# A change to a kernel

A Trainium2 kernel in Tile. Each change is traced through the code before it is run; then its result is given, and at the end why.

## The inputs

From the reference program:

~~~python
D_MODEL = 2048
BATCH = 1
SEQ = 512
DEPTH = 1
CHUNK = 64
Q_BLOCK = 128
D_SSM = D_MODEL // 2
SSD_HEADDIM = 64
SSD_HEADS = D_SSM // SSD_HEADDIM
SSD_GROUPS = 2
SSD_STATE = 128
SSD_CONV = 4
SSD_CONV_DIM = D_SSM + 2 * SSD_GROUPS * SSD_STATE
MLA_V = 128
MLA_HEADS = (D_MODEL - D_SSM) // MLA_V
MLA_NOPE = 128
MLA_ROPE = 64
MLA_Q_RANK = 512
MLA_KV_RANK = 256
ROPE_THETA = 10000.0
D_IN_PROJ = D_SSM + SSD_CONV_DIM + SSD_HEADS + MLA_Q_RANK + MLA_KV_RANK + MLA_ROPE
D_FF = 5632
FFN_CONV = 3
PLE_DIM = 256
NORM_EPS = 1e-6
kernel_name = "hybrid_ssd_mla_convffn_ple_block"
~~~

The reference program's inputs, by name, type and shape:

~~~text
x: float32 [1, 512, 2048]
p: float32 [1, 1, 512, 256]
positions: int32 [1, 512]
mix_norm_w: float32 [1, 2048]
w_in: float32 [1, 2048, 3408]
conv_w: float32 [1, 4, 1536]
conv_b: float32 [1, 1536]
dt_bias: float32 [1, 16]
a_log: float32 [1, 16]
d_skip: float32 [1, 16]
ssd_norm_w: float32 [1, 1024]
q_a_norm_w: float32 [1, 512]
w_q_b: float32 [1, 512, 1536]
kv_a_norm_w: float32 [1, 256]
w_kv_b: float32 [1, 256, 2048]
w_out: float32 [1, 2048, 2048]
ffn_norm_w: float32 [1, 2048]
w_ffn_up: float32 [1, 2048, 11264]
ffn_conv_w: float32 [1, 3, 11264]
ffn_conv_b: float32 [1, 11264]
w_ffn_down: float32 [1, 5632, 2048]
ple_norm_w: float32 [1, 2048]
w_ple_gate: float32 [1, 2048, 2048]
b_ple_gate: float32 [1, 2048]
w_ple_proj: float32 [1, 256, 2048]
ple_post_norm_w: float32 [1, 2048]
final_norm_w: float32 [2048]
~~~

## The kernel

This version passes the check below.

~~~python
import math
from contextlib import ExitStack
import concourse.bass as bass
import concourse.tile as tile
from concourse import mybir
from concourse._compat import with_exitstack
F32 = mybir.dt.float32
F32R = mybir.dt.float32r
I32 = mybir.dt.int32
AF = mybir.ActivationFunctionType
ALU = mybir.AluOpType
AX = mybir.AxisListType
P = 128
S = 512
NT = S // P
DM = 2048
KT = DM // P
D_SSM = 1024
NH = 16
HD = 64
CH = 64
NST = 128
QR = 512
KVR = 256
MH = 8
NOPE = 128
ROPE = 64
VD = 128
DFF = 5632
PLE = 256
EPS = 1e-6
SCALE = 1.0 / math.sqrt(NOPE + ROPE)
BIG = 3.0e38
PI = 3.1415925
RND = 12582912.0
INV710 = 0.0014084508238220826
D710 = 6.0288706728107443e-05
INV2PI = 0.15915494309189535
C2A = 6.28125
C2B = 0.0019350051879882812
C2C = 3.019915981956753e-07
_LAYOUT = [
    ("ident", 128), ("mixg", 16), ("ones", 128), ("mhalf", 4),
    ("strict", 128), ("tri", 128), ("minmask", 128), ("freq", 1), ("sgn", 1),
    ("ffng", 16), ("pleg", 16), ("qag", 4), ("kvag", 2), ("ssdg", 8),
    ("convw", 48), ("convb", 12), ("dskip", 8), ("dtb", 1), ("alog", 1),
    ("fcw", 264), ("fcb", 88),
]
_OFF = {}
_o = 0
for _n, _w in _LAYOUT:
    _OFF[_n] = (_o, _w)
    _o += _w
NCONST = _o
NEARLY = 128 + 16 + 128 + 4
@with_exitstack
def block_kernel(ctx, tc, ins, out, dbg=None, stop=None):
    nc = tc.nc
    PS = bass.MemoryType.PSUM
    x, p, positions, consts = ins["x"], ins["p"], ins["positions"], ins["consts"]
    w_in, w_q_b, w_kv_b, w_out = ins["w_in"], ins["w_q_b"], ins["w_kv_b"], ins["w_out"]
    w_up, w_down = ins["w_ffn_up"], ins["w_ffn_down"]
    w_gate, w_proj = ins["w_ple_gate"], ins["w_ple_proj"]
    cpool = ctx.enter_context(tc.tile_pool(name="cpool", bufs=1))
    small = ctx.enter_context(tc.tile_pool(name="small", bufs=1))
    wpool = ctx.enter_context(tc.tile_pool(name="wpool", bufs=1))
    spool = ctx.enter_context(tc.tile_pool(name="spool", bufs=64))
    dpool = ctx.enter_context(tc.tile_pool(name="dpool", bufs=1, space=bass.MemoryType.DRAM))
    psum = ctx.enter_context(tc.tile_pool(name="psum", bufs=8, space=PS))
    cnt = [0]
    def nm(s):
        cnt[0] += 1
        return f"{s}_{cnt[0]}"
    def slot(name, dt=F32):
        return spool.tile([P, 512], dt, tag="s", name=nm(name))
    def bank(name):
        return psum.tile([P, 512], F32, tag="ps", name=nm(name))
    def tiny(name, w=4, bufs=6):
        return small.tile([P, w], F32, tag=f"t{w}_{bufs}", name=nm(name), bufs=bufs)
    def D(name, ap):
        if dbg is not None:
            dbg(nc, name, ap)
    cst = cpool.tile([P, NCONST], F32, name="cst")
    nc.scalar.dma_start(cst[:, :NEARLY], consts[:, :NEARLY])
    def C(name, a=0, b=None):
        o, w = _OFF[name]
        return cst[:, o + a:o + (w if b is None else b)]
    ident = C("ident")
    ones = C("ones")
    onesr = cpool.tile([P, P], F32R, name="onesr")
    nc.vector.tensor_copy(onesr, ones)
    def shaped(t, shape):
        if len(shape) == 2:
            return t[:, :shape[0] * shape[1]].rearrange("p (a b) -> p a b", a=shape[0])
        return t[:, :shape[0]]
    def wload(src, shape):
        raw = wpool.tile([P, 1024], F32, tag="raw", name=nm("raw"), bufs=3)
        v = shaped(raw, shape)
        nc.sync.dma_start(v, src)
        return v
    def wparts(shape):
        hi = wpool.tile([P, 1024], F32R, tag="hi", name=nm("whi"), bufs=3)
        lo = wpool.tile([P, 1024], F32R, tag="lo", name=nm("wlo"), bufs=3)
        return shaped(hi, shape), shaped(lo, shape)
    def wsplit(src, shape):
        raw = wload(src, shape)
        hi, lo = wparts(shape)
        nc.scalar.copy(hi, raw)
        nc.vector.tensor_tensor(lo, raw, hi.bitcast(F32), ALU.subtract)
        return hi, lo
    def wunit(w, k0, nk, c0, ncol):
        return wsplit(w[k0 * P:(k0 + nk) * P, c0:c0 + ncol].rearrange("(k p) c -> p k c", p=P),
                      (nk, ncol))
    class Stream:
        def __init__(self, specs):
            self.specs, self.i = specs, 0
            self.nxt = wunit(*specs[0])
        def get(self):
            cur = self.nxt
            self.i += 1
            self.nxt = wunit(*self.specs[self.i]) if self.i < len(self.specs) else None
            return cur
    def acc3(ps, a, b, first, last):
        nc.tensor.matmul(ps, a[0], b[0], start=first, stop=False)
        nc.tensor.matmul(ps, a[0], b[1], start=False, stop=False)
        nc.tensor.matmul(ps, a[1], b[0], start=False, stop=last)
    def cols(w, k, m):
        return w[0][:, k, m * P:(m + 1) * P], w[1][:, k, m * P:(m + 1) * P]
    def split(src, name, new=None):
        hi = (new or slot)(name + "h", F32R)
        lo = (new or slot)(name + "l", F32R)
        nc.scalar.copy(hi, src)
        nc.vector.tensor_tensor(lo, src, hi.bitcast(F32), ALU.subtract)
        return hi, lo
    def split_gain(src, g, name):
        hi = slot(name + "h", F32R)
        lo = slot(name + "l", F32R)
        nc.scalar.activation(hi, src, AF.Copy, scale=g)
        nc.vector.scalar_tensor_tensor(lo, src, g, hi.bitcast(F32), ALU.mult, ALU.subtract)
        return hi, lo
    class SumSq:
        def __init__(self, name):
            self.name, self.n, self.acc = name, 0, None
        def add(self, src):
            sq = slot(self.name + "sq")
            nc.scalar.activation(sq, src, AF.Square)
            if self.n == 0:
                self.acc = sq
            else:
                nc.gpsimd.tensor_tensor(self.acc, self.acc, sq, ALU.add)
            self.n += 1
        def tok(self, dim):
            ps = bank(self.name + "ss")
            for t in range(NT):
                nc.tensor.matmul(ps[:, t:t + 1], self.acc[:, t * P:(t + 1) * P], ones[:, 0:1],
                                 start=True, stop=True)
            ms = tiny("ms")
            nc.vector.tensor_scalar(ms, ps[:, :NT], 1.0 / dim, EPS, ALU.mult, ALU.add)
            self.rt = tiny("rt")
            nc.gpsimd.tensor_tensor(self.rt, ms, C("mhalf"), ALU.pow)
            return self.rt
        def diag(self):
            hi = small.tile([P, NT], F32R, tag="rth", name=nm("rth"), bufs=2)
            lo = tiny("rtl")
            nc.vector.tensor_copy(hi, self.rt)
            nc.vector.tensor_tensor(lo, self.rt, hi.bitcast(F32), ALU.subtract)
            self.dg = []
            for v in (hi.bitcast(F32), lo):
                d = slot("dg", F32R)
                nc.vector.tensor_tensor(d.rearrange("p (t q) -> p t q", t=NT),
                                        ident.unsqueeze(1).to_broadcast([P, NT, P]),
                                        v.unsqueeze(2).to_broadcast([P, NT, P]), ALU.mult)
                self.dg.append(d)
        def bcast(self):
            pb = bank(self.name + "bc")
            for i in range(2):
                nc.tensor.matmul(pb, onesr, self.dg[i], start=i == 0, stop=i == 1)
            rb = slot(self.name + "rb")
            nc.scalar.copy(rb, pb)
            return rb
    def drive(main, filler):
        debt = 0.0
        for wait in main:
            debt += wait
            while debt > 0.0 and filler is not None:
                d = next(filler, None)
                if d is None:
                    filler = None
                else:
                    debt -= d
    xd = dpool.tile([KT, P, S], F32, name="xd")
    ph1 = ctx.enter_context(ExitStack())
    ext = ph1.enter_context(tc.tile_pool(name="ext1", bufs=1))
    def eslot(name, dt=F32):
        return ext.tile([P, 512], dt, tag="e", name=nm(name), bufs=8)
    xg = []
    n0 = SumSq("n0")
    idle = slot("idle", mybir.dt.bfloat16)
    nc.vector.memset(idle, 0.0)
    nc.scalar.activation(slot("idle")[:, :8], idle[:, :8], AF.Copy, scale=0.0)
    pwarm = bank("warm")
    for _ in range(8):
        nc.tensor.matmul(pwarm, idle[:, :P], idle, start=True, stop=True)
    psA = [bank(f"pa{m}") for m in range(7)]
    wA = []
    xr = [None]
    def prep_x(kt):
        if kt == 0:
            xr[0] = shaped(wpool.tile([P, 1024], F32, tag="raw", name=nm("raw"), bufs=3), (NT, 256))
            for i in range(2):
                nc.sync.dma_start(xr[0][:, :, i * P:(i + 1) * P],
                                  x[:, i * P:(i + 1) * P].rearrange("(t p) f -> p t f", p=P))
        elif kt % 2 == 0:
            xr[0] = wload(x[:, kt * P:(kt + 2) * P].rearrange("(t p) f -> p t f", p=P), (NT, 256))
        pt = bank("xt")
        for t in range(NT):
            nc.tensor.transpose(pt[:, t * P:(t + 1) * P], xr[0][:, t, (kt % 2) * P:(kt % 2 + 1) * P], ident)
        xg.append(split_gain(pt, C("mixg", kt, kt + 1), "xg"))
        xt = slot("xt")
        nc.vector.tensor_copy(xt, pt)
        nc.gpsimd.dma_start(xd[kt], xt)
        n0.add(xt)
    def prep_w(kt):
        raw = wload(w_in[kt * P:(kt + 1) * P, 2560:3408], (848,))
        hi, lo = wparts((848,))
        for a, b, o in (((0, 256, 16), (256, 832, 16)) if kt == 0 else ((0, 832, 16),)) + ((832, 848, -832),):
            nc.scalar.copy(hi[:, a:b], raw[:, a + o:b + o])
            nc.vector.tensor_tensor(lo[:, a:b], raw[:, a + o:b + o], hi[:, a:b].bitcast(F32), ALU.subtract)
        wA.append((hi, lo))
    lead = 3
    nx = nw = 0
    for kt in range(KT):
        while nx < min(KT, kt + 1 + min(lead, kt + 1)):
            prep_x(nx)
            nx += 1
        while nw < min(KT, kt + 2):
            prep_w(nw)
            nw += 1
        if kt == 3:
            nc.sync.dma_start(cst[:, NEARLY:], consts[:, NEARLY:])
        if kt == KT - 1:
            n0.tok(DM)
            n0.diag()
        hi, lo = wA[kt]
        for m in range(7):
            if kt == KT - 1 and m == 5:
                rb0 = n0.bcast()
            c0, c1 = m * P, min(848, (m + 1) * P)
            acc3(psA[m][:c1 - c0], (hi[:, c0:c1], lo[:, c0:c1]), xg[kt], kt == 0, kt == KT - 1)
    order = [4, 5, 0, 1, 2, 3] + [-4, -3, -2, -1]
    st = Stream([(w_in, u * 4, 4, 1024 + g * 256, 256) for g in order for u in range(4)])
    nq, nk = SumSq("nq"), SumSq("nk")
    qa, kva = [], []
    for m in range(6):
        t = slot("qa")
        nc.vector.tensor_tensor(t, psA[m], rb0, ALU.mult)
        (qa if m < 4 else kva).append(t)
        (nq if m < 4 else nk).add(t)
    kd = slot("kd")
    nc.vector.tensor_tensor(kd[:80], psA[6][:80], rb0[:80], ALU.mult)
    D("qa", qa[0])
    D("kd", kd[:80])
    def softplus_dt():
        dta = slot("dta")
        nc.gpsimd.memset(dta[:64], 0.0)
        xb = slot("xb")
        nc.vector.tensor_copy(xb[:16], kd[64:80])
        nc.vector.tensor_scalar(xb[:16], xb[:16], C("dtb")[:16], None, ALU.add)
        ax = slot("ax")
        nc.vector.scalar_tensor_tensor(ax[:16], xb[:16], -1.0, xb[:16], ALU.mult, ALU.max)
        ex = slot("ex")
        nc.scalar.activation(ex[:16], ax[:16], AF.Exp, scale=-1.0)
        ea = tiny("ea", 1)
        nc.scalar.activation(ea[:16], C("alog")[:16], AF.Exp)
        den = slot("den")
        nc.vector.tensor_scalar(den[:16], ex[:16], 2.0, None, ALU.add)
        nc.vector.reciprocal(den[:16], den[:16])
        nc.vector.tensor_tensor(ex[:16], ex[:16], den[:16], ALU.mult)
        nc.vector.tensor_tensor(den[:16], ex[:16], ex[:16], ALU.mult)
        pl = ax
        nc.vector.tensor_scalar(pl[:16], den[:16], 1.0 / 17, None, ALU.mult)
        for c in (15, 13, 11, 9, 7, 5, 3):
            nc.vector.scalar_tensor_tensor(pl[:16], pl[:16], 1.0 / c, den[:16], ALU.add, ALU.mult)
        nc.vector.scalar_tensor_tensor(pl[:16], pl[:16], 1.0, ex[:16], ALU.add, ALU.mult)
        nc.vector.tensor_scalar(xb[:16], xb[:16], 0.0, None, ALU.max)
        nc.vector.scalar_tensor_tensor(dta[:16], pl[:16], 2.0, xb[:16], ALU.mult, ALU.add)
        nc.vector.tensor_scalar(dta[32:48], dta[:16], ea[:16], -1.0, ALU.mult, ALU.mult)
        D("dta", dta[:64])
        return dta
    dta = softplus_dt()
    xs = ext.tile([P, 8, S], F32, tag="big", name="xs", bufs=1)
    bc = {}
    zt = [None] * 8
    conv_done = set()
    def conv_x(j, ps):
        u = slot("u")
        nc.vector.tensor_tensor(u, ps, rb0, ALU.mult)
        o = slot("cv")
        cw = C("convw", j * 4, j * 4 + 4)
        nc.scalar.activation(o, u, AF.Identity, scale=cw[:, 3:4], bias=C("convb", j, j + 1))
        for d in (1, 2, 3):
            nc.vector.scalar_tensor_tensor(o[:, d:], u[:, :S - d], cw[:, 3 - d:4 - d], o[:, d:],
                                           ALU.mult, ALU.add)
        if j < 8:
            dst = xs[:, j]
        else:
            dst = slot("bc")
            bc[j - 8] = dst
        nc.scalar.activation(dst, o, AF.Silu)
        conv_done.add(j)
    def in_proj_rest():
        for g in order:
            ps = [bank("pd"), bank("pd")]
            for u in range(4):
                w = st.get()
                for m in range(2):
                    for k in range(4):
                        acc3(ps[m], cols(w, k, m), xg[u * 4 + k], u == 0 and k == 0, u == 3 and k == 3)
                if u == 3:
                    for m in range(2):
                        if g >= 0:
                            conv_x(g * 2 + m, ps[m])
                        else:
                            j = (g + 4) * 2 + m
                            zt[j] = slot("z")
                            nc.vector.tensor_tensor(zt[j], ps[m], rb0, ALU.mult)
                yield 5.2
    def rope_tables():
        posi = slot("posi", I32)
        nc.sync.dma_start(posi, positions[0:1, :].to_broadcast([P, S]))
        ang = slot("ang")
        nc.vector.tensor_copy(ang, posi)
        nc.vector.tensor_scalar(ang, ang, C("freq"), None, ALU.mult)
        q1 = slot("q1")
        nc.vector.tensor_scalar(q1, ang, INV710, RND, ALU.mult, ALU.add)
        nc.vector.tensor_scalar(q1, q1, RND, None, ALU.subtract)
        q1h = slot("q1h", F32R)
        nc.vector.tensor_copy(q1h, q1)
        q1l = slot("q1l")
        nc.vector.tensor_tensor(q1l, q1, q1h.bitcast(F32), ALU.subtract)
        nc.vector.scalar_tensor_tensor(ang, q1h.bitcast(F32), -710.0, ang, ALU.mult, ALU.add)
        nc.vector.scalar_tensor_tensor(ang, q1l, -710.0, ang, ALU.mult, ALU.add)
        nc.vector.tensor_scalar(q1, q1, D710, None, ALU.mult)
        q3 = slot("q3")
        nc.vector.tensor_tensor(q3, ang, q1, ALU.add)
        nc.vector.tensor_scalar(q3, q3, INV2PI, RND, ALU.mult, ALU.add)
        nc.vector.tensor_scalar(q3, q3, RND, None, ALU.subtract)
        for cc in (C2A, C2B, C2C):
            nc.vector.scalar_tensor_tensor(ang, q3, -cc, ang, ALU.mult, ALU.add)
        nc.vector.tensor_tensor(ang, ang, q1, ALU.add)
        nc.vector.tensor_scalar(ang, ang, PI, -PI, ALU.min, ALU.max)
        sint, cost = slot("sint"), slot("cost")
        nc.scalar.activation(sint, ang, AF.Sin)
        nc.scalar.activation(cost, ang, AF.Sin, scale=0.5)
        nc.vector.tensor_tensor(cost, cost, cost, ALU.mult)
        nc.vector.tensor_scalar(cost, cost, -2.0, 1.0, ALU.mult, ALU.add)
        nc.vector.tensor_scalar(sint, sint, C("sgn"), None, ALU.mult)
        return sint, cost
    def rotate(dst, src, rows, co, si):
        tmp = slot("rt")
        for b0 in range(0, rows, 64):
            nc.vector.tensor_tensor(tmp[b0:b0 + 32], src[b0 + 32:b0 + 64], si[b0 + 32:b0 + 64], ALU.mult)
            nc.vector.tensor_tensor(tmp[b0 + 32:b0 + 64], src[b0:b0 + 32], si[b0:b0 + 32], ALU.mult)
        nc.vector.tensor_tensor(dst[:rows], src[:rows], co[:rows], ALU.mult)
        nc.vector.tensor_tensor(dst[:rows], dst[:rows], tmp[:rows], ALU.add)
    A = {}
    def mla_prep():
        yield 15.0
        nq.tok(QR)
        A["rk_t"] = nk.tok(KVR)
        yield 5.0
        nq.diag()
        nk.diag()
        yield 3.0
        A["rq"] = nq.bcast()
        A["rk"] = nk.bcast()
        yield 2.0
        sint, cost = rope_tables()
        yield 15.0
        kr = slot("kr")
        rotate(kr, kd, 64, cost, sint)
        nc.vector.tensor_copy(kr[64:128], kr[:64])
        A["kr"] = kr
        A["krh"], A["krl"] = split(kr, "kr")
        D("kr", kr)
        A["cosq"], A["sinq"] = slot("cosq"), slot("sinq")
        nc.vector.tensor_tensor(A["cosq"], cost, A["rq"], ALU.mult)
        nc.vector.tensor_tensor(A["sinq"], sint, A["rq"], ALU.mult)
        yield 7.0
    def mla_split():
        A["kg"] = [split_gain(kva[j], C("kvag", j, j + 1), "kg") for j in range(2)]
        yield 0.0
        A["qg"] = [split_gain(qa[j], C("qag", j, j + 1), "qg") for j in range(4)]
        yield 3.0
    dense = in_proj_rest()
    drive(mla_prep(), dense)
    while not conv_done.issuperset((8, 9, 10, 11, 0, 1, 2, 3)):
        next(dense)
    D("xs", xs[:, 0])
    D("b0", bc[0])
    dtt = small.tile([P, 4, 64], F32, name="dtt")
    cda = small.tile([P, 8, 16], F32, name="cda")
    dtt = small.tile([P, NT, 64], F32, name="dtt")
    cda = small.tile([P, NT, 16], F32, name="cda")
    adh = small.tile([P, NT, 16], F32R, name="adh")
    adl = small.tile([P, NT, 16], F32, name="adl")
    strictr = cpool.tile([P, P], F32R, name="strictr")
    def ssd_setup():
        yield 5.0
        pdt = bank("pdt")
        for q in range(NT):
            nc.tensor.transpose(pdt[:, q * 64:(q + 1) * 64], dta[:64, q * P:(q + 1) * P], ident[:64, :64])
        nc.vector.tensor_copy(dtt, pdt[:, :256].rearrange("p (q c) -> p q c", q=NT))
        nc.vector.tensor_copy(adh, dtt[:, :, 32:48])
        nc.vector.tensor_tensor(adl, dtt[:, :, 32:48], adh.bitcast(F32), ALU.subtract)
        nc.vector.tensor_copy(strictr, C("strict"))
        yield 3.0
        pcd = bank("pcd")
        for q in range(1, NT - 1):
            nc.tensor.matmul(pcd[:, q * 16:(q + 1) * 16], ones, dtt[:, q, 32:48], start=True, stop=True)
        nc.scalar.activation(cda[:, 1:NT - 1], pcd[:, 16:(NT - 1) * 16].rearrange("p (c h) -> p c h", h=16), AF.Exp)
    def h3(t, h=8):
        return t.rearrange("p (h d) -> p h d", h=h)
    def ssd_group(g):
        G = {}
        cb_, cc_ = bc[g], bc[2 + g]
        hst = [None]
        hs = slice(g * 8, g * 8 + 8)
        def seg_a(q):
            cs = slice(q * P, (q + 1) * P)
            v = G[q] = {}
            if q > 0:
                ab = v["ab"] = eslot("ab")
                nc.gpsimd.tensor_copy(h3(ab), dtt[:, q, 32 + g * 8:40 + g * 8].unsqueeze(2).to_broadcast([P, 8, HD]))
            v["rh"] = []
            for hh in range(2):
                for i, part in enumerate((adh.bitcast(F32), adl)):
                    t = eslot("rh", F32R)
                    h0 = g * 8 + hh * 4
                    eng = nc.vector if i == 0 else nc.gpsimd
                    eng.tensor_tensor(h3(t, 4), part[:, q, h0:h0 + 4].unsqueeze(2).to_broadcast([P, 4, P]),
                                      C("tri").unsqueeze(1).to_broadcast([P, 4, P]), ALU.mult)
                    v["rh"].append(t)
            px = bank("px")
            for j in range(4):
                nc.tensor.transpose(px[:, j * P:(j + 1) * P], xs[:, g * 4 + j, cs], ident)
            pb = bank("pb")
            nc.tensor.transpose(pb[:, :P], cb_[:, cs], ident)
            nc.tensor.matmul(pb[:, P:2 * P], cb_[:, cs], cc_[:, cs], start=True, stop=True)
            xdt = v["xdt"] = slot("xdt")
            nc.vector.tensor_tensor(h3(xdt), h3(px), dtt[:, q, hs].unsqueeze(2).to_broadcast([P, 8, HD]), ALU.mult)
            bt = v["bt"] = small.tile([P, P], F32, tag="bt", name=nm("bt"), bufs=2)
            nc.scalar.copy(bt, pb[:, :P])
            cbm = v["cbm"] = small.tile([P, P], F32, tag="cbm", name=nm("cbm"), bufs=2)
            nc.vector.tensor_tensor(cbm, pb[:, P:2 * P], C("tri"), ALU.mult)
        def seg_b(q):
            v = G[q]
            v["el"] = []
            if q < NT - 1:
                xdd = v["xdd"] = slot("xdd")
            for hh in range(2):
                pg = bank("pg")
                for i in range(2):
                    nc.tensor.matmul(pg, strictr, v["rh"][hh * 2 + i], start=i == 0, stop=i == 1)
                el = slot("el")
                nc.scalar.activation(el, pg, AF.Exp)
                if q < NT - 1:
                    hc = slice(hh * 256, hh * 256 + 256)
                    nc.vector.tensor_tensor(h3(xdd[:, hc], 4), h3(v["xdt"][:, hc], 4),
                                            h3(el, 4)[:, :, P - 1:P].to_broadcast([P, 4, HD]), ALU.mult)
                nc.vector.tensor_tensor(h3(el, 4), h3(el, 4), v["cbm"].unsqueeze(1).to_broadcast([P, 4, P]),
                                        ALU.mult)
                v["el"].append(el)
            if q > 0:
                pe = bank("pe")
                for j in range(4):
                    nc.tensor.matmul(pe[:, j * P:(j + 1) * P], v["ab"][:, j * P:(j + 1) * P], C("tri"),
                                     start=True, stop=True)
                ec = v["ec"] = slot("ec")
                nc.scalar.activation(ec, pe, AF.Exp)
        def seg_c(q):
            v = G[q]
            if q > 0:
                po = v["po"] = bank("po")
                for j in range(4):
                    nc.tensor.matmul(po[:, j * P:(j + 1) * P], hst[0][:, j * P:(j + 1) * P],
                                     cc_[:, q * P:(q + 1) * P], start=True, stop=True)
            if q < NT - 1:
                hn = slot("hst")
                if q > 0:
                    nc.vector.tensor_tensor(h3(hn), h3(hst[0]), cda[:, q, hs].unsqueeze(2).to_broadcast([P, 8, HD]),
                                            ALU.mult)
                pst = bank("pst")
                nc.tensor.matmul(pst, v["bt"], v["xdd"], start=True, stop=True)
                if q > 0:
                    nc.vector.tensor_tensor(hn, pst, hn, ALU.add)
                else:
                    nc.scalar.copy(hn, pst)
                hst[0] = hn
            py = v["py"] = bank("py")
            for h in range(8):
                nc.tensor.matmul(py[(h % 2) * 64:(h % 2) * 64 + 64, (h // 2) * P:(h // 2 + 1) * P],
                                 v["xdt"][:, h * HD:(h + 1) * HD], v["el"][h // 4][:, (h % 4) * P:(h % 4 + 1) * P],
                                 start=True, stop=True)
            xv = xs[:, g * 4:g * 4 + 4, q * P:(q + 1) * P]
            nc.gpsimd.tensor_tensor(xv, xv, C("dskip", g * 4, g * 4 + 4).unsqueeze(2).to_broadcast([P, 4, P]),
                                    ALU.mult)
            if q > 0:
                yt = slot("yt")
                nc.vector.tensor_tensor(yt, v["po"], v["ec"], ALU.mult)
                nc.vector.tensor_tensor(yt, py, yt, ALU.add)
                nc.gpsimd.tensor_tensor(xv, xv, h3(yt, 4), ALU.add)
            else:
                nc.vector.tensor_tensor(xv, h3(py, 4), xv, ALU.add)
            del G[q]
        seg_a(0)
        yield 4.0
        seg_b(0)
        yield 3.0
        for q in range(NT):
            if q < NT - 1:
                seg_a(q + 1)
            yield 4.0
            seg_c(q)
            if q < NT - 1:
                yield 1.5
                seg_b(q + 1)
                yield 3.0
    y_parts = {}
    def gate_norm(g):
        ny = SumSq("ny")
        js = range(g * 4, g * 4 + 4)
        for j in js:
            nc.scalar.activation(zt[j], zt[j], AF.Silu)
        for j in js:
            nc.vector.tensor_tensor(zt[j], zt[j], xs[:, j], ALU.mult)
            ny.add(zt[j])
        yield 2.0
        ny.tok(512)
        ny.diag()
        yield 4.0
        rb = ny.bcast()
        for j in js:
            nc.vector.tensor_tensor(zt[j], zt[j], rb, ALU.mult)
            y_parts[j] = split_gain(zt[j], C("ssdg", j, j + 1), "ys")
        yield 4.0
    drive(ssd_setup(), dense)
    for g in range(2):
        while not conv_done.issuperset(range(g * 4, g * 4 + 4)):
            next(dense)
        drive(ssd_group(g), dense)
    while zt[3] is None:
        next(dense)
    drive(gate_norm(0), dense)
    drive(mla_split(), dense)
    for _ in dense:
        pass
    D("y", xs[:, 0])
    D("y7", xs[:, 7])
    rq, rk, rk_t, kg, kr, krh, krl, cosq, sinq, qg = [
        A[n] for n in ("rq", "rk", "rk_t", "kg", "kr", "krh", "krl", "cosq", "sinq", "qg")]
    ym = [None]
    def mla_weights(hp):
        wq = []
        for u in range(2):
            raw = wload(w_q_b[u * 256:(u + 1) * 256, hp * 384:(hp + 1) * 384]
                        .rearrange("(k p) c -> p k c", p=P), (2, 384))
            hi, lo = wparts((2, 384))
            for a, b, w, o in ((0, 256, 128, 0), (256, 384, 64, 128)):
                for k in range(2):
                    rv = raw[:, k].rearrange("p (h c) -> p h c", h=2)[:, :, o:o + w]
                    hv = hi[:, k, a:b].rearrange("p (h c) -> p h c", h=2)
                    lv = lo[:, k, a:b].rearrange("p (h c) -> p h c", h=2)
                    nc.scalar.copy(hv, rv)
                    nc.vector.tensor_tensor(lv, rv, hv.bitcast(F32), ALU.subtract)
            wq.append((hi, lo))
        return wq
    def mla_pair(hp):
        qn, kn, kf, qf, qst = [], [], [], [], []
        wkv = wunit(w_kv_b, 0, 2, hp * 512, 512)
        for m in range(2):
            ps = bank("pk")
            for kt in range(2):
                acc3(ps, cols(wkv, kt, 2 * m), kg[kt], kt == 0, kt == 1)
            t = slot("kf")
            nc.vector.tensor_tensor(t, ps, rk, ALU.mult)
            kf.append(t)
            kn.append(split(t, "kn"))
        wq = mla_weights(hp)
        for m in range(3):
            ps = bank("pq")
            for kt in range(4):
                acc3(ps, cols(wq[kt // 2], kt % 2, m), qg[kt], kt == 0, kt == 3)
            t = slot("qf")
            if m < 2:
                nc.vector.tensor_tensor(t, ps, rq, ALU.mult)
            else:
                rotate(t, ps, 128, cosq, sinq)
            qf.append(t)
            if m < 2:
                qn.append(split(t, "qn"))
                continue
            for i in range(2):
                r, o = slice(i * 64, i * 64 + 64), slice(64 - i * 64, 128 - i * 64)
                st_ = slot("qs", F32R)
                nc.scalar.copy(st_[r], t[r])
                nc.vector.tensor_tensor(st_[o], t[r], st_[r].bitcast(F32), ALU.subtract)
                qst.append(st_)
        wv = [t.rearrange("p k (h c) -> p k h c", h=2)[:, :, :, P:] for t in wkv]
        vh, vl = eslot("vh", F32R), eslot("vl", F32R)
        v2 = eslot("v2", F32R)
        vf = eslot("vf")
        vp = []
        for t in range(NT):
            ps = bank("pv")[:, :256]
            for kt in range(2):
                acc3(ps, (kg[kt][0][:, t * P:(t + 1) * P], kg[kt][1][:, t * P:(t + 1) * P]),
                     (wv[0][:, kt], wv[1][:, kt]), kt == 0, kt == 1)
            rkt = rk_t[:, t:t + 1]
            if t < 3:
                hi, lo = (vh[:, t * 256:(t + 1) * 256], vl[:, t * 256:(t + 1) * 256]) if t < 2 \
                    else (v2[:, :256], v2[:, 256:])
                nc.scalar.activation(hi, ps, AF.Copy, scale=rkt)
                nc.vector.scalar_tensor_tensor(lo, ps, rkt, hi.bitcast(F32), ALU.mult, ALU.subtract)
                vp.append((hi, lo))
            else:
                nc.scalar.activation(vf[:, :256], ps, AF.Copy, scale=rkt)
                vp.append(vf[:, :256])
        if hp == 0:
            D("qn", qf[0])
            D("qr", qf[2])
            D("kn", kf[0])
            D("v3", vp[3])
        yield 5.0
        prob = {}
        def scores(i):
            rr = slice(i * 64, i * 64 + 64)
            for qb in range(NT):
                qs = slice(qb * P, (qb + 1) * P)
                n = (qb + 1) * P
                ps = bank("psc")
                if qb == 0:
                    nc.tensor.matmul(ps[:, :n], qf[i][:, qs], kf[i][:, :n], start=True, stop=False)
                    nc.tensor.matmul(ps[:, :n], qf[2][rr, qs], kr[rr, :n], start=False, stop=True)
                else:
                    acc3(ps[:, :n], (qn[i][0][:, qs], qn[i][1][:, qs]),
                         (kn[i][0][:, :n], kn[i][1][:, :n]), True, False)
                    nc.tensor.matmul(ps[:, :n], qst[i][:, qs], krh[:, :n], start=False, stop=False)
                    nc.tensor.matmul(ps[:, :n], qst[i][rr, qs], krl[rr, :n], start=False, stop=True)
                nc.vector.tensor_tensor(ps[:, qb * P:n], ps[:, qb * P:n], C("minmask"), ALU.min)
                mx = tiny("mx", 1, 8)
                nc.vector.reduce_max(mx, ps[:, :n], AX.X)
                nc.vector.tensor_scalar(mx, mx, -SCALE, None, ALU.mult)
                pr = slot("pr")
                sm = tiny("sm", 1, 8)
                nc.scalar.activation(pr[:, :n], ps[:, :n], AF.Exp, scale=SCALE, bias=mx, accum_out=sm)
                rs = tiny("rs", 1, 8)
                nc.vector.reciprocal(rs, sm)
                nc.vector.tensor_scalar(pr[:, :n], pr[:, :n], rs, None, ALU.mult)
                prob[i, qb] = pr
        pt_parts = {}
        def transposes(i):
            for kb in range(NT):
                pt = bank("pt")
                for qb in range(kb, NT):
                    nc.tensor.transpose(pt[:, qb * P:(qb + 1) * P], prob[i, qb][:, kb * P:(kb + 1) * P], ident)
                cs = slice(kb * P, S)
                if kb < 3:
                    ph, pl = slot("ph", F32R), slot("pl", F32R)
                    nc.scalar.copy(ph[:, cs], pt[:, cs])
                    nc.vector.tensor_tensor(pl[:, cs], pt[:, cs], ph[:, cs].bitcast(F32), ALU.subtract)
                    pt_parts[i, kb] = (ph, pl)
                else:
                    pf = small.tile([P, P], F32, tag="pf", name=nm("pf"), bufs=2)
                    nc.scalar.copy(pf, pt[:, cs])
                    pt_parts[i, kb] = pf
        def values(i):
            pv = bank("po")
            hc = slice(i * P, (i + 1) * P)
            for kb in range(NT):
                cs = slice(kb * P, S)
                pp = pt_parts[i, kb]
                if kb < 3:
                    acc3(pv[:, cs], (vp[kb][0][:, hc], vp[kb][1][:, hc]), (pp[0][:, cs], pp[1][:, cs]),
                         kb == 0, False)
                else:
                    nc.tensor.matmul(pv[:, cs], vp[kb][:, hc], pp, start=False, stop=True)
            j = hp * 2 + i
            if j == 0:
                ym[0] = ext.tile([P, 8, S], F32R, tag="big", name="ymh", bufs=1)
            hi, lo = ym[0][:, j], slot("ymlo", F32R)
            nc.scalar.copy(hi, pv)
            nc.vector.tensor_tensor(lo, pv, hi.bitcast(F32), ALU.subtract)
            y_parts[8 + j] = (hi, lo)
        scores(0)
        yield 5.0
        scores(1)
        yield 2.0
        transposes(0)
        yield 4.0 if hp else 10.0
        values(0)
        transposes(1)
        yield 6.0
        values(1)
    xT = [None] * KT
    def w_out_gen(half, st, done):
        for cu in range(8):
            ps = [bank("pw"), bank("pw")]
            for u in range(2):
                w = st.get()
                for m in range(2):
                    for k in range(4):
                        acc3(ps[m], cols(w, k, m), y_parts[half * 8 + u * 4 + k], u == 0 and k == 0,
                             u == 1 and k == 3)
                if u == 1:
                    for m in range(2):
                        j = cu * 2 + m
                        if xT[j] is None:
                            xT[j] = slot("xT")
                            nc.sync.dma_start(xT[j], xd[j])
                        nc.vector.tensor_tensor(xT[j], ps[m], xT[j], ALU.add)
                        done(j)
                yield 5.2
    def w_out_specs(half):
        return [(w_out, half * 8 + u * 4, 4, cu * 256, 256) for cu in range(8) for u in range(2)]
    pnd = dpool.tile([NT, 4, P, 512], F32, name="pnd")
    prs = small.tile([P, NT], F32, name="prs")
    def proj_gen():
        praw = wload(p.rearrange("(t p) f -> p t f", p=P), (NT, 256))
        pp = []
        for k in range(2):
            pt = bank("ppt")
            for t in range(NT):
                nc.tensor.transpose(pt[:, t * P:(t + 1) * P], praw[:, t, k * P:(k + 1) * P], ident)
            pp.append(split(pt, "pT"))
        yield 1.7
        pss = small.tile([P, NT, 4], F32, name="pss")
        for nb in range(4):
            w = wunit(w_proj, 0, 2, nb * 512, 512)
            for t in range(NT):
                ts = slice(t * P, (t + 1) * P)
                ps = bank("pp")
                for k in range(2):
                    acc3(ps, (pp[k][0][:, ts], pp[k][1][:, ts]), (w[0][:, k], w[1][:, k]), k == 0, k == 1)
                pr = slot("prj")
                nc.scalar.copy(pr, ps)
                nc.gpsimd.dma_start(pnd[t, nb], pr)
                nc.scalar.activation(pr, ps, AF.Square, accum_out=pss[:, t, nb:nb + 1])
            yield 5.2
        ms = tiny("ms")
        nc.vector.reduce_sum(ms, pss, AX.X)
        nc.vector.tensor_scalar(ms, ms, 1.0 / DM, EPS, ALU.mult, ALU.add)
        nc.gpsimd.tensor_tensor(prs, ms, C("mhalf"), ALU.pow)
    def chain(*gens):
        for g in gens:
            yield from g
    def mla():
        for hp in range(4):
            yield from mla_pair(hp)
    main = mla()
    gn = gate_norm(1)
    next(gn)
    next(main)
    next(gn)
    next(main)
    next(gn)
    fill = chain(w_out_gen(0, Stream(w_out_specs(0)), lambda j: None), proj_gen())
    drive(main, fill)
    for _ in fill:
        pass
    n1 = SumSq("n1")
    xg = [None] * KT
    def renorm(j, gname, nsum):
        xg[j] = split_gain(xT[j], C(gname, j, j + 1), "xg")
        nsum.add(xT[j])
    NCK = DFF // 512
    def up_specs(c):
        return [(w_up, u * 4, 4, part * DFF + c * 512 + h * 256, 256)
                for h in range(2) for part in range(2) for u in range(4)]
    def down_specs(c):
        return [(w_down, c * 4, 4, cu * 256, 256) for cu in range(8)]
    specs = w_out_specs(1) + up_specs(0)
    for c in range(NCK):
        specs += (up_specs(c + 1) if c + 1 < NCK else []) + down_specs(c)
    specs += [(w_gate, u * 2, 2, nb * 512, 512) for nb in range(4) for u in range(8)]
    st = Stream(specs)
    for _ in w_out_gen(1, st, lambda j: renorm(j, "ffng", n1)):
        pass
    D("x1", xT[5])
    ph1.close()
    ph2 = ctx.enter_context(ExitStack())
    ext2 = ph2.enter_context(tc.tile_pool(name="ext2", bufs=1))
    def fslot(name, dt=F32):
        return ext2.tile([P, 512], dt, tag="f", name=nm(name), bufs=16)
    rbf = [None]
    def ffn_conv(t, ps):
        u = fslot("u")
        nc.vector.tensor_tensor(u, ps, rbf[0], ALU.mult)
        o = fslot("o")
        cw = C("fcw", t * 3, t * 3 + 3)
        nc.scalar.activation(o, u, AF.Identity, scale=cw[:, 2:3], bias=C("fcb", t, t + 1))
        for d in (1, 2):
            nc.vector.scalar_tensor_tensor(o[:, d:], u[:, :S - d], cw[:, 2 - d:3 - d], o[:, d:],
                                           ALU.mult, ALU.add)
        return o
    def ffn_up(c):
        gp = []
        for h in range(2):
            pss = []
            for part in range(2):
                ps = [bank("pu"), bank("pu")]
                for u in range(4):
                    w = st.get()
                    for m in range(2):
                        for k in range(4):
                            acc3(ps[m], cols(w, k, m), xg[u * 4 + k], u == 0 and k == 0, u == 3 and k == 3)
                    if c == 0 and h == 0 and part == 1:
                        if u == 0:
                            n1.tok(DM)
                            n1.diag()
                        elif u == 1:
                            rbf[0] = n1.bcast()
                pss.append(ps)
            for m in range(2):
                t = c * 4 + h * 2 + m
                a = ffn_conv(t, pss[0][m])
                b = ffn_conv(44 + t, pss[1][m])
                nc.scalar.activation(a, a, AF.Silu)
                nc.vector.tensor_tensor(a, a, b, ALU.mult)
                gp.append(split(a, "g"))
                if t == 0:
                    D("g0", a)
        return gp
    n2 = SumSq("n2")
    def ffn_down(c, gp, last):
        for cu in range(8):
            w = st.get()
            for m in range(2):
                j = cu * 2 + m
                ps = bank("pn")
                for k in range(4):
                    acc3(ps, cols(w, k, m), gp[k], k == 0, k == 3)
                nc.vector.tensor_tensor(xT[j], ps, xT[j], ALU.add)
                if last:
                    renorm(j, "pleg", n2)
    gp = ffn_up(0)
    for c in range(NCK):
        gn = ffn_up(c + 1) if c + 1 < NCK else None
        ffn_down(c, gp, c == NCK - 1)
        gp = gn
    D("x2", xT[5])
    ph2.close()
    ext3 = ctx.enter_context(tc.tile_pool(name="ext3", bufs=1))
    bcs = []
    for name in ("ple_post_norm_w", "b_ple_gate", "final_norm_w"):
        b = ext3.tile([P, DM], F32, name=name)
        nc.sync.dma_start(b, ins[name][0:1, :].to_broadcast([P, DM]))
        bcs.append(b)
    pwb, bgb, fwb = bcs
    fss = small.tile([P, NT, 4], F32, name="fss")
    fms = small.tile([P, NT], F32, name="fms")
    xk, pn = {}, {}
    def x_back(nb, t):
        px = bank("pxt")
        for j in range(4):
            nc.tensor.transpose(px[:, j * P:(j + 1) * P], xT[nb * 4 + j][:, t * P:(t + 1) * P], ident)
        xk[t, nb] = slot("xk")
        nc.scalar.copy(xk[t, nb], px)
    def embed(nb, t):
        cs = slice(nb * 512, (nb + 1) * 512)
        pn[t, nb] = slot("pn")
        nc.sync.dma_start(pn[t, nb], pnd[t, nb])
        nc.vector.scalar_tensor_tensor(pn[t, nb], pn[t, nb], prs[:, t:t + 1], pwb[:, cs], ALU.mult, ALU.mult)
    rt2 = [None]
    gts = {}
    def gate_a(t, nb, ps):
        gt = gts[t, nb] = ext3.tile([P, 512], F32, tag="gt", name=nm("gt"), bufs=4)
        nc.vector.scalar_tensor_tensor(gt, ps, rt2[0][:, t:t + 1], bgb[:, nb * 512:(nb + 1) * 512],
                                       ALU.mult, ALU.add)
        nc.scalar.activation(gt, gt, AF.Sigmoid)
    def gate_b(t, nb):
        cs = slice(nb * 512, (nb + 1) * 512)
        gt, o = gts[t, nb], pn[t, nb]
        nc.vector.tensor_tensor(o, gt, o, ALU.mult)
        nc.vector.tensor_tensor(o, xk[t, nb], o, ALU.add)
        nc.scalar.activation(gt, o, AF.Square, accum_out=fss[:, t, nb:nb + 1])
        if nb < 3:
            nc.gpsimd.tensor_tensor(o, o, fwb[:, cs], ALU.mult)
        if nb == 2:
            nc.vector.reduce_sum(fms[:, t:t + 1], fss[:, t, :3], AX.X)
            nc.vector.tensor_scalar(fms[:, t:t + 1], fms[:, t:t + 1], 1.0 / DM, EPS, ALU.mult, ALU.add)
    frs = {}
    def final_a(t):
        ms = tiny("fm", 1, 4)
        nc.vector.tensor_scalar(ms, fss[:, t, 3:4], 1.0 / DM, fms[:, t:t + 1], ALU.mult, ALU.add)
        frs[t] = tiny("fr", 1, 4)
        nc.gpsimd.tensor_tensor(frs[t], ms, C("mhalf", 0, 1), ALU.pow)
    def final_b(t, nb):
        cs = slice(nb * 512, (nb + 1) * 512)
        o, fr = pn[t, nb], frs[t]
        if nb == 3:
            nc.vector.scalar_tensor_tensor(o, o, fr, fwb[:, cs], ALU.mult, ALU.mult)
        elif nb == 2 and t == NT - 1:
            nc.vector.tensor_scalar(o, o, fr, None, ALU.mult)
        else:
            nc.scalar.activation(o, o, AF.Copy, scale=fr)
        (nc.scalar if nb == 1 and t == NT - 1 else nc.sync).dma_start(out[t * P:(t + 1) * P, cs], o)
    def gate_mm(ps, t, w, kt):
        ts = slice(t * P, (t + 1) * P)
        acc3(ps, (xg[kt][0][:, ts], xg[kt][1][:, ts]), (w[0][:, kt % 2], w[1][:, kt % 2]),
             kt == 0, kt == KT - 1)
    for nb in range(4):
        ps = [bank("pg") for _ in range(NT)]
        late = 3 if nb == 3 else 0
        for u in range(8 - late):
            w = st.get()
            for k in range(2):
                for t in range(NT):
                    gate_mm(ps[t], t, w, u * 2 + k)
            if nb == 0 and u >= 1 and u <= 4:
                for t in range(NT):
                    x_back(u - 1, t)
            if nb == 0 and u == 5:
                rt2[0] = n2.tok(DM)
            if u == 4:
                for t in range(NT):
                    embed(nb, t)
        if late:
            ws = [st.get() for _ in range(late)]
            with tc.manual_schedule():
                for t in range(NT):
                    for i, w in enumerate(ws):
                        for k in range(2):
                            gate_mm(ps[t], t, w, (8 - late + i) * 2 + k)
                    gate_a(t, nb, ps[t])
                    if t > 0:
                        for i in (3, 0, 1):
                            final_b(t - 1, i)
                    gate_b(t, nb)
                    if t > 0:
                        final_b(t - 1, 2)
                    final_a(t)
                for i in (2, 0, 1, 3):
                    final_b(NT - 1, i)
        else:
            for t in range(NT):
                gate_a(t, nb, ps[t])
            for t in range(NT):
                gate_b(t, nb)
_INV_FREQ = [
    1.0, 0.7498942017555237, 0.5623413324356079, 0.4216965138912201,
    0.3162277638912201, 0.23713737726211548, 0.17782793939113617, 0.1333521455526352,
    0.10000000149011612, 0.0749894231557846, 0.05623413249850273, 0.04216964915394783,
    0.03162277489900589, 0.023713737726211548, 0.017782794311642647, 0.013335213996469975,
    0.009999999776482582, 0.007498942315578461, 0.005623413249850273, 0.0042169648222625256,
    0.003162277629598975, 0.0023713738191872835, 0.0017782794311642647, 0.0013335214462131262,
    0.0010000000474974513, 0.0007498941849917173, 0.000562341301701963, 0.0004216965171508491,
    0.0003162277571391314, 0.00023713737027719617, 0.00017782794020604342, 0.0001333521504420787,
]
_W = ["w_in", "w_q_b", "w_kv_b", "w_out", "w_ffn_up", "w_ffn_down", "w_ple_gate", "w_ple_proj"]
def _arrays(inputs):
    import numpy as np
    a = {k: np.ascontiguousarray(v) for k, v in inputs.items()}
    f = np.float32
    def cols(v):
        return v.reshape(-1, P).T
    def pad(v):
        o = np.zeros((P, v.shape[1]), f)
        o[:v.shape[0]] = v
        return o
    i, j = np.arange(P)[:, None], np.arange(P)[None, :]
    fr = np.array(_INV_FREQ, f)
    parts = {
        "ident": np.eye(P, dtype=f),
        "ones": np.ones((P, P), f),
        "mhalf": np.full((P, 4), -0.5, f),
        "strict": (i > j).astype(f),
        "tri": (i <= j).astype(f),
        "minmask": np.where((i < CH) & (j >= CH), -BIG, BIG).astype(f),
        "freq": np.tile(fr, 4)[:, None],
        "sgn": np.where((np.arange(P) % 64) < 32, 1.0, -1.0).astype(f)[:, None],
        "mixg": cols(a["mix_norm_w"]), "ffng": cols(a["ffn_norm_w"]), "pleg": cols(a["ple_norm_w"]),
        "qag": cols(a["q_a_norm_w"]), "kvag": cols(a["kv_a_norm_w"]), "ssdg": cols(a["ssd_norm_w"]),
        "convw": a["conv_w"].reshape(4, 12, P).transpose(2, 1, 0).reshape(P, 48),
        "convb": cols(a["conv_b"]),
        "dskip": np.repeat(a["d_skip"].reshape(8, 2), HD, axis=1).T,
        "dtb": pad(a["dt_bias"].reshape(16, 1)), "alog": pad(a["a_log"].reshape(16, 1)),
        "fcw": a["ffn_conv_w"].reshape(3, 88, P).transpose(2, 1, 0).reshape(P, 264),
        "fcb": cols(a["ffn_conv_b"]),
    }
    d = {"consts": np.ascontiguousarray(np.concatenate([parts[n] for n, _ in _LAYOUT], axis=1))}
    d["x"] = a["x"].reshape(S, DM)
    d["p"] = a["p"].reshape(S, PLE)
    d["positions"] = a["positions"].reshape(1, S)
    for k in _W:
        d[k] = a[k].reshape(a[k].shape[1:])
    d["b_ple_gate"] = a["b_ple_gate"].reshape(1, DM)
    d["ple_post_norm_w"] = a["ple_post_norm_w"].reshape(1, DM)
    d["final_norm_w"] = a["final_norm_w"].reshape(1, DM)
    return d
def kernel(**inputs):
    import numpy as _np
    import concourse.bacc as _bacc
    import concourse.tile as _tile
    from concourse import mybir as _mybir
    from concourse.bass_utils import run_bass_kernel_spmd as _run
    nc = _bacc.Bacc("TRN2", target_bir_lowering=False, num_devices=1)
    arrays, aps = {}, {}
    for name, a in _arrays(inputs).items():
        arrays[f"in_{name}_dram"] = a
        aps[name] = nc.dram_tensor(f"in_{name}_dram", a.shape, _mybir.dt.from_np(a.dtype),
                                   kind="ExternalInput").ap()
    out = nc.dram_tensor("out_0_dram", (S, DM), F32, kind="ExternalOutput").ap()
    with _tile.TileContext(nc) as tc:
        block_kernel(tc, aps, out)
    r = _run(nc, [arrays], core_ids=[0])
    return r.results[0]["out_0_dram"].reshape(1, S, DM)
~~~

## The check

Each version is built for the chip and then run in the instruction-level simulator with its race detector on. The run must end, and the outputs must be finite and agree with the reference within bounds. A version can fail by a data race, a semaphore race, a deadlock, NaN or inf, wrong values, a read of memory that it has not written, or a refusal by the build. The simulator fills memory that was never written with NaN and refuses most reads of bytes that still belong to an earlier tile. Tile gives a tile its slot at its first write; tiles of one tag take their slots in the order in which the code first writes them, while other ready work may be reordered; a deadlock over slots is found when the kernel is built. The race detector takes semaphore waits and drains, with what follows from them, as order. Queue order serves between TensorE's matmuls and transposes, except in the row-tile case below; on another engine it does not order a compute instruction's write after an earlier compute instruction's read, whatever the distance. It also counts as data races, when nothing orders them, two engines on one PSUM bank and 32-partition quadrant, reads included; two matmuls from different row tiles of one tiling mode into one bank and quadrant; and two Pool instructions in which different Q7 cores both read or both write the same 16 partitions, the cores being counted from each operand's start partition. A wait on an engine's compute instruction covers its earlier compute instructions. Most reads of SBUF or PSUM bytes last written under another tensor's name are refused, padding included.

## Change 1, to the kernel above

~~~diff
--- before.py
+++ after.py
@@ -64,7 +64,7 @@
     cpool = ctx.enter_context(tc.tile_pool(name="cpool", bufs=1))
     small = ctx.enter_context(tc.tile_pool(name="small", bufs=1))
     wpool = ctx.enter_context(tc.tile_pool(name="wpool", bufs=1))
-    spool = ctx.enter_context(tc.tile_pool(name="spool", bufs=64))
+    spool = ctx.enter_context(tc.tile_pool(name="spool", bufs=55))
     dpool = ctx.enter_context(tc.tile_pool(name="dpool", bufs=1, space=bass.MemoryType.DRAM))
     psum = ctx.enter_context(tc.tile_pool(name="psum", bufs=8, space=PS))
     cnt = [0]
~~~

### Trace

1. The diff has one hunk. `spool = ctx.enter_context(tc.tile_pool(name="spool", bufs=64))` becomes `bufs=55`. Every `slot(...)` tile is [P, 512] of 4-byte type or smaller under the single tag "s", so that tag drops from 64 to 55 slots. No shape, index, PSUM bank, DMA or engine choice changes.

2. Space. Each slot is 2048 bytes per partition, so the pool shrinks by 9 × 2048 = 18432 bytes. SBUF use only falls, and a refusal for lack of room is closed.

3. Stale bytes. Could fewer slots let a tile be overwritten while it is still read? A slot is handed on only after the release of its tile, and the release depends on all accessors. Too few slots therefore show up as waiting, not as corruption. The question becomes how many "s" tiles must be live at once.

4. Tiles alive at the entry to the FFN. `w_out_gen` does `xT[j] = slot("xT")` for j = 0..15, which makes 16. They stay live through every `nc.vector.tensor_tensor(xT[j], ps[m], xT[j], ALU.add)` or its `ffn_down` counterpart, and through `x_back` at the end. `renorm` does `xg[j] = split_gain(xT[j], ...)` with `slot(name + "h", F32R)` and `slot(name + "l", F32R)`, so 16 × 2 = 32. These are read by `acc3(ps[m], cols(w, k, m), xg[u * 4 + k], ...)` in every `ffn_up(c)`, c = 0..10. The sum is 48.

5. `rbf[0] = n1.bcast()` in `ffn_up(0)` returns `rb = slot(self.name + "rb")`. Each `ffn_conv` reads it up to c = 10, giving 49. The square accumulator and the two `dg` tiles are released after `tok` and `bcast`, so they are not counted.

6. First trip, `ffn_up(0)`: h = 0, 1 and m = 0, 1 give four `gp.append(split(a, "g"))`, each taking two "s" slots through the default `slot`, so 8. The `u` and `o` tiles come from `fslot` in ext2 and do not count. Running total: 49 + 8 = 57, against 55 slots. After three splits the count is 55, so the fourth split finds none free.

7. A counter-check against the passing version. In code order `ffn_up(1)` adds 8 more before `ffn_down(0)`, which gives 65, one more than 64. That seems to contradict a pass. It resolves because `ffn_down(0)` first writes no "s" tile (`renorm` runs only when `last`). Its weights and banks follow those of `ffn_up(1)`, whose convolutions need only the 16 ext2 slots: eight convolutions of two tiles. So `ffn_down(0)` can run while the last split of `gn` waits, and then `gp` is freed. Code-order peak alone is therefore not proof.

8. Can the same reordering rescue step 6? Each `ffn_down(0)` output does `acc3(ps, cols(w, k, m), gp[k], k == 0, k == 3)` over k = 0..3, so it needs all four pairs. None of the six allocated `gp` tiles can be released before the fourth pair exists. `xT` must survive to the end.

9. Could `xg` or `rb` be released by running later `ffn_up` calls ahead? Their last readers sit in `ffn_up(10)`. Its weights come from `Stream` through tags "raw", "hi" and "lo" with `bufs=3`, after `down_specs(0)`, whose eight units are held until the `ffn_down(0)` matmuls consume them. These are first written in code order, so the stream stops there. The cycle is closed: last `gp` split → slot → release of `gp`, `xg` or `rb` → `ffn_down(0)` → last `gp` split.

10. Earlier phases, briefly. During the SSD part `xg` 32, `qa`/`kva` 6, `rb0`, `dta`, `bc` 4, `rq`/`rk` 2, `cosq`/`sinq` 2 and `kr` with its parts 3 already make 51, before `xdt`, `xdd`, `el`, `ec`, `hst`, `yt` and the growing `zt`. A stall there is plausible too. It would be the same kind of failure, only earlier.

11. Weighing. The need for 57 slots holds on every schedule, because it rests on data dependencies and the stream order. No race, stale read or value change arises, since waiting precedes any reuse. The forecast is a slot deadlock found when the kernel is built.

Verdict before the run: it deadlocks (chance of passing: 3 in 100).

### Result

The version deadlocked.

~~~text
DeadlockException: Deadlock detected!
Tile gh_1349_6451 (needed by I-6453, InstTensorCopy from kernel.py::132) is waiting for a slot of tag 's' of pool 'spool' (bufs=55); all of that tag's slots are held by gh_1303_6153, gh_1309_6171, gh_1343_6433, gl_1304_6154, gl_1310_6172, gl_1344_6434, n1rb_1292_6077, xT_1040_4802, xT_1041_4805, xT_1091_4995, xT_1092_4998, xT_699_3384, xT_700_3387, xT_722_3495, xT_723_3498, xT_792_3798, xT_793_3801, xT_846_3997, xT_847_4000, xT_916_4300, xT_917_4303, xT_970_4499, xT_971_4502, xgh_1158_5309, xgh_1161_5316, xgh_1172_5386, xgh_1175_5394, xgh_1186_5464, xgh_1189_5472, xgh_1200_5542, xgh_1203_5550, [cut]
Tile whi_1442_7085 (needed by I-7087, InstTensorCopy from kernel.py::108) is waiting for a slot of tag 'hi' of pool 'wpool' (bufs=3); all of that tag's slots are held by whi_1417_6951, whi_1432_7017, whi_1437_7051.
Tile raw_1456_7185 (needed by I-7186, InstDMACopy from kernel.py::99) is waiting for a slot of tag 'raw' of pool 'wpool' (bufs=3); all of that tag's slots are held by raw_1441_7083, raw_1446_7117, raw_1451_7151.
If the tiles on a line above must be live at the same time, raise bufs= for their tag or give some of them another tag.
  line 1014, in kernel: with _tile.TileContext(nc) as tc:
~~~

## Trying a fix

Steps 6 and 8 found it: `gh_1349` is the fourth `split(a, "g")`, and the holders include six `gh`/`gl` tiles and `n1rb_1292`. The printed list is cut. The repair can take FFN tiles off tag "s"; `ext2` is open exactly while `gp` lives.

~~~diff
--- before.py
+++ after.py
@@ -793,4 +793,6 @@
     def fslot(name, dt=F32):
         return ext2.tile([P, 512], dt, tag="f", name=nm(name), bufs=16)
+    def gslot(name, dt=F32):
+        return ext2.tile([P, 512], dt, tag="g", name=nm(name), bufs=8)
     rbf = [None]
     def ffn_conv(t, ps):
@@ -828,5 +830,5 @@
                 nc.scalar.activation(a, a, AF.Silu)
                 nc.vector.tensor_tensor(a, a, b, ALU.mult)
-                gp.append(split(a, "g"))
+                gp.append(split(a, "g", gslot))
                 if t == 0:
                     D("g0", a)
~~~

Tag "s" then needs 49 of 55 tiles in the FFN. The eight `gp` tiles fill tag "g"; those of the next trip wait for `ffn_down`, which needs neither "g" nor "f" slots, while sixteen "f" slots hold all eight convolutions. The gate phase peaks near 53. Space is 55 + 24 = 79 slots against 64 + 16 = 80 in the passing version. The remaining risk is a miscounted late wait. Chance of passing: 88 in 100.

The patched version passed the check.

The pass confirms that 55 "s" slots suffice once `gp` has its own tag; it was not run on a chip. The patch cures the fault. The forecast's "49 of 55" omits `n2`: the last `ffn_down` reaches 50. The patch gives up 16384 of the 18432 bytes saved while `ext2` is open, and early slots for the next trip's splits. Moving the fourth pair alone would likely do; no run tested that.

## Why change 1 failed

The rule that decides the case comes from the message: a tile waits until a slot of its tag is free, and tiles that must be live together need that many slots. Nothing on the cycle could give one back, because the output groups of `ffn_down(0)` need all of `gp`, and the weight tags stop the stream before the readers that would free `xg`. Before the change, 64 slots left seven to spare over the 57 needed at this point.

On a chip. The build stops while the instructions are being ordered, so no program exists and nothing reaches a chip.

The trace in hindsight. The forecast was right. Step 6 decided it with its count against the slots, and the message names the tile that the step foretold. Step 9 gave the weight stream as what closes the cycle, and the "hi" and "raw" lines agree. Step 8's conclusion holds, though partial sums over the first three pairs could be issued: step 9's three-slot weight tags stop them after three of the eight units. Step 10's doubt, "A stall there is plausible too", is settled: the patched version passes with `bufs=55`, so the SSD phase fits. Its 51 includes `dta`, whose last readers are the transposes of `ssd_setup`, so 50 of those tiles are still live when `xdt` is written. Step 7's point, that a peak in code order may exceed the slots, is borne out too: in code order two trips ask tag "g" for 16 tiles, and the patched version passes with 8.

To carry over. When a change lowers `bufs` on a tag, count the tiles whose last readers cannot run until the next tile of the tag has been written, add that tile, and compare the sum, not the peak in code order, with the slots. Then check whether the bounded weight stream can reach any reader that would free one.
